# A change to a kernel

A Trainium2 kernel in raw Bass. Each change is traced through the code before it is run; then its result is given, and at the end why.

## The inputs

From the reference program:

~~~python
D_MODEL = 1024
BATCH = 1
SEQ = 512
DEPTH = 1
PLE_DIM = 256
D_FF = 2816
MLA_HEADS = 8
MLA_NOPE = 64
MLA_ROPE = 32
MLA_QK = MLA_NOPE + MLA_ROPE
MLA_V = 64
MLA_Q_RANK = 256
MLA_KV_RANK = 128
ROPE_THETA = 10000.0
DIFF_HEADS = 4
DIFF_QK = 64
DIFF_V = 2 * DIFF_QK
MIX_WIDTH = MLA_HEADS * MLA_V + DIFF_HEADS * DIFF_V
IN_SIZES = (MLA_Q_RANK, MLA_KV_RANK, MLA_ROPE,
            DIFF_HEADS * 2 * DIFF_QK, DIFF_HEADS * 2 * DIFF_QK, DIFF_HEADS * DIFF_V)
N_IN = sum(IN_SIZES)
IN_OFFSETS = [int(v) for v in np.cumsum(IN_SIZES)[:-1]]
Q_BLOCK = 128
EPS = 1e-6
CHUNK = 64
N_META = 16
HEAD_DIM = 64
ROPE_DIM = HEAD_DIM // 4
ROPE_THETA_2 = 500000.0
SB_HEADS = 8
DSA_HEADS = 8
KV_LATENT = 128
NOPE_DIM = HEAD_DIM - ROPE_DIM
IDX_HEADS = 8
IDX_DIM = 64
TOPK_MAX = 256
N_GROUPS = 4
EXP_PER_GROUP = 8
N_EXPERTS = N_GROUPS * EXP_PER_GROUP
TOP_E = 2
D_EXPERT = 512
EXPERT_BLOCK = 128
NORM_EPS = 1e-6
SB_W = SB_HEADS * HEAD_DIM
DSA_W = DSA_HEADS * HEAD_DIM
def setup_inputs(seed=0):
    out = dict(first_inputs(seed))
    for name, value in second_inputs(seed + 1).items():
        if name != "x":
            out[name + "_2"] = value
    return out
def setup_inputs(seed=0):
    import zlib
    import numpy as np
    out = dict(_drawn_inputs(seed))
    spreads = {}
    factors = {'g_ffn1': 2.9,
     'g_q_lat': 8.0,
     'g_kv_lat': 4.904,
     'g_mla_q': 8.0,
     'g_mla_k': 7.337,
     'g_diff_q': 3.609,
     'g_diff_k': 3.032,
     'g_diff_sub': 3.057,
     'g_ffn2': 3.96,
     'g_ple_in': 6.951,
     'b_ple_gate': 6.067,
     'g_ple_out': 3.373,
     'norm_mix_g_2': 3.454,
     'b_group_2': 48.168,
     'b_router_2': 41.064,
     'norm_final_g_2': 8.1,
     'norm_ffn_g_2': 8.0}
    for name, (base, spread) in spreads.items():
        noise = np.random.default_rng([zlib.crc32(name.encode()), seed]).standard_normal(out[name].shape)
        drawn = base * np.exp(spread * noise) if base else spread * noise
        out[name] = __import__('jax').numpy.asarray(drawn.astype(out[name].dtype))
    for name, factor in factors.items():
        out[name] = (out[name] * factor).astype(out[name].dtype)
    return out
~~~

## The kernel

This version passes the check below. Parts that the changes do not touch are left out, as marked.

~~~python
from contextlib import ExitStack
import numpy as np
import concourse.bass as bass
from concourse import mybir
from concourse.bass import ds
F32 = mybir.dt.float32
I32 = mybir.dt.int32
U32 = mybir.dt.uint32
ALU = mybir.AluOpType
ACT = mybir.ActivationFunctionType
# ... lines 11 to 17 stand in the diff
S2 = S1 + META
FF = 2816
FT = FF // P
TOK_TILES = [(0, 128), (128, 128), (256, 128), (384, 128), (512, 16)]
# ... lines 22 to 25 left out
MLA_SCALE = 96 ** -0.5
HEAD_SCALE = 64 ** -0.5
# ... lines 28 to 37 left out
    def psum(self, PS, bank, lo=0, hi=P):
# ... lines 39 to 45 left out
    def matmul(self, nc, PS, bank, lhsT, rhs, start, stop, lo=0, m=P):
        for c in range(self.cuts):
            last = nc.tensor.matmul(PS[lo:lo + m, bank + c, 0:self.n], lhsT,
                                    rhs[:, c * self.n:(c + 1) * self.n], start=start, stop=stop)
        return last
G1 = Geometry(S1, 1)
G2 = Geometry(S2, 2)
class Seen:
    def __init__(self):
        self.n = 0
    def after(self, k=1):
        self.n += k
        return self.n
class Ring:
    def __init__(self):
        self.next, self.loads, self.uses = 0, [0, 0], [0, 0]
    def chunk(self, dmas=1):
        s = self.next
        self.next ^= 1
        self.loads[s] += 16 * dmas
        self.uses[s] += 1
        return s, self.loads[s], self.uses[s]
    def looped(self, i, k, dmas=1):
        s = self.next ^ k
        return s, i * (16 * dmas) + (self.loads[s] + 16 * dmas), i + (self.uses[s] + 1)
    def loop_over(self, count, dmas=1):
        for s in range(2):
            self.loads[s] += 16 * dmas * count
            self.uses[s] += count
SHAPE_CONSTS = (("ident", P), ("tri", P), ("before", P), ("strict", P), ("negdiag", P), ("bd64", P), ("bd32", P),
# ... lines 76 to 81 left out
def gain_columns(inputs):
# ... lines 83 to 87 left out
    for x in ("q", "k"):
        gain = np.asarray(inputs["g_mla_" + x])[0]
        got[f"mla_{x}_nope"], got[f"mla_{x}_rope"] = columns(gain[:64], 2), columns(gain[64:], 4)
    bias = np.concatenate([np.asarray(inputs["b_group_2"])[0], np.asarray(inputs["b_router_2"])[0]])
    got["router_bias"] = np.tile(bias[None], (P, 1))
    for n, _ in GAINS[-4:]:
# ... lines 94 to 119 left out
    c["c_cos1"] = np.tile(np.cos(ang).T, (4, 1)).astype(f)
    c["c_sin1"] = np.tile(np.sin(ang).T, (4, 1)).astype(f)
# ... lines 122 to 148 left out
def program(nc, I, out, dbg=None, stop=99):
    ctx = ExitStack()
    with ctx:
        HT0, XN0, WS0, CONST0 = 0, 4224, 8448, 14592
        WORK0, WORDS = 16512, 53200
        M = ctx.enter_context(nc.sbuf_tensor("M", [P, WORDS], F32))
        PS = ctx.enter_context(nc.psum_tensor("PS", [P, 8, 512], F32))
        def at(off, *shape, rows=(0, P), dt=None):
            size = int(np.prod(shape))
            assert off + size <= WORDS, (off, size)
            ap = M[rows[0]:rows[1], off:off + size]
            if dt is not None:
                ap = ap.bitcast(dt)
            if len(shape) == 2:
                return ap.rearrange("p (a b) -> p a b", b=shape[1])
            if len(shape) == 3:
                return ap.rearrange("p (a b c) -> p a b c", b=shape[1], c=shape[2])
            return ap
        hT = at(HT0, KD, S2)
        h1 = hT[:, :, META:S2]
        xnT = at(XN0, KD, S2)
        slots = [at(WS0 + 3072 * s, 3072) for s in range(2)]
        def slot(s, off, *shape):
            return at(WS0 + 3072 * s + off, *shape)
# ... lines 173 to 177 left out
        C = {n: const(w) for n, w in SHAPE_CONSTS}
# ... lines 179 to 182 left out
        ones, lam_tmp, neg_lam, eps_col = const(P), const(8), const(1), const(1)
        def sem(name):
            return ctx.enter_context(nc.semaphore(name))
        consts_in = sem("consts_in")
        ones_set = sem("ones_set")
        stage_done = sem("stage_done")
        w_ready = [sem(f"w_ready{s}") for s in range(2)]
        w_used = [sem(f"w_used{s}") for s in range(2)]
        out_done = sem("out_done")
        WORKERS = 4
        stage_no = {}
        def stage(eng, name):
            n = stage_no[name] = stage_no.get(name, 0) + 1
            eng.drain().then_inc(stage_done, 1)
            eng.wait_ge(stage_done, WORKERS * n)
# ... lines 198 to 205 left out
        def sems(*names):
            return [sem(n) for n in names]
# ... lines 208 to 214 left out
        credits = [(w_used[0], 1), (w_used[1], 1), (tp_free, 2), (ffh_ready, 2), (acc_free, 2)]
        rings = {e: Ring() for e in ("pe", "act", "dve", "pool", "sp")}
# ... lines 217 to 219 left out
        def after(e, s, k=1):
            count(e, s)
            return seen[e][id(s)].after(k)
# ... lines 223 to 225 left out
        LN = "natural_log"
        def norm_pe(pe, G):
            for a in range(KD):
                pe.wait_ge(sq_ready, after("pe", sq_ready))
                last = G.matmul(nc, PS, 6, ones, xnT[:, a, 0:G.T], a == 0, a == KD - 1)
            last.then_inc(ss_ready, 1)
        def norm_act(act, G, src):
            for a in range(KD):
                nc.scalar.activation(xnT[:, a, 0:G.T], src[:, a, :], ACT.Square).then_inc(sq_ready, 1)
            nc.scalar.preload_act_table_set(LN)
            act.wait_ge(ss_ready, after("act", ss_ready))
            nc.scalar.activation(G.row(lnv[:, 0:G.T]), G.psum(PS, 6), ACT.Ln, bias=eps_col, scale=1.0 / D)
            act.drain()
            nc.scalar.activation(rstd[:, 0:G.T], lnv[:, 0:G.T], ACT.Exp, scale=-0.5).then_inc(rstd_ready, 1)
        def norm_dve(dve, G, src, gain, dest=None, signal=True):
            dest = xnT if dest is None else dest
            dve.wait_ge(rstd_ready, after("dve", rstd_ready))
            for a in range(KD):
                last = nc.vector.scalar_tensor_tensor(dest[:, a, 0:G.T], src[:, a, :], gain[:, a:a + 1],
                                                      rstd[:, 0:G.T], ALU.mult, ALU.mult)
                if signal:
                    last.then_inc(xn_ready, 1)
# ... lines 248 to 270 left out
        def residual_dve(dve, scale):
            ring = rings["dve"]
            with dve.Fori(0, KD // 2) as i:
                for k in range(2):
                    s, ready, use = ring.looped(i, k)
# ... lines 276 to 282 left out
        def ffn_sp(sp, gate, up, down):
            ring = rings["sp"]
            with sp.Fori(0, FT // 2) as i:
                for k in range(2):
                    s, ready, use = ring.looped(i, k, 2)
# ... lines 288 to 293 left out
        def ffn_pe(pe):
# ... lines 295 to 298 left out
            with pe.Fori(0, FT // 2) as i:
                for k in range(2):
                    s, ready, use = ring.looped(i, k, 2)
# ... lines 302 to 325 left out
        def ffn_dve(dve):
            ring, base = rings["dve"], count("dve", sg_ready)
            with dve.Fori(0, FT // 2) as i:
                for k in range(2):
                    s, ready, use = ring.looped(i, k, 2)
# ... lines 331 to 340 left out
        def load_pe(pe):
# ... lines 342 to 344 left out
            for a in range(KD):
                pe.wait_ge(tp_free, after("pe", tp_free))
# ... lines 347 to 349 left out
        def load_dve(dve):
            nc.vector.memset(ones, 1.0)
            nc.vector.memset(eps_col, EPS).then_inc(ones_set, 1)
            for a in range(KD):
                dve.wait_ge(tp_ready, after("dve", tp_ready))
                nc.vector.tensor_copy(h1[:, a, :], PS[:, a % 2, :]).then_inc(tp_free, 1)
        cos1, sin1 = at(WORK0, S1), at(WORK0 + 512, S1)
        QT, KT = at(WORK0 + 1024, 8, S1), at(WORK0 + 5120, 8, S1)
        V1 = at(WORK0 + 9216, 4, S1)
        QD, KDf = at(WORK0 + 11264, 4, S1), at(WORK0 + 13312, 4, S1)
        VD = at(WORK0 + 15360, 4, S1)
        qlat, kvlat, krope = at(WORK0 + 17408, 2, S1), at(WORK0 + 18432, S1), at(WORK0 + 18944, S1)
        SQ, RS = at(WORK0 + 19456, 4, S1), at(WORK0 + 21504, 4, S1)
        T1, T2 = at(WORK0 + 23552, 2, S1), at(WORK0 + 24576, 2, S1)
# ... lines 364 to 376 stand in the diff
            for c, (cols, parts) in enumerate(((256, ((0, 0, P), (1, P, P))), (160, ((2, 0, P), (3, P, 32))))):
                s, ready, use = ring.chunk()
                pe.wait_ge(w_ready[s], ready)
                w = slot(s, 0, KD, cols)
                for bank, lo, m in parts:
                    for a in range(KD):
                        if bank == 0:
                            pe.wait_ge(xn_ready, tiles + a + 1)
# ... lines 385 to 399 stand in the diff
                act.wait_ge(w_used[s], use + 1)
                for t, m in tiles:
# ... lines 402 to 422 stand in the diff
                                               ALU.mult, ALU.mult)
            nc.vector.scalar_tensor_tensor(kvlat, PS[:, 2, :], g["g_kv_lat"], RS[:, 2, :], ALU.mult, ALU.mult)
            nc.vector.scalar_tensor_tensor(krope[0:32, :], PS[0:32, 3, :], g["mla_k_rope"][0:32], RS[0:32, 3, :],
# ... lines 426 to 607 stand in the diff
                sp.dma_start(slot(s, 0, KD, 256), w_in[:, :, 1440 + 256 * c:1696 + 256 * c]).then_inc(w_ready[s], 16)
        PM1, PTM, OSM = at(WORK0 + 17408, 3, S1), at(WORK0 + 18944, 3, S1), at(WORK0 + 20480, 2, S1)
        BIASD = at(WORK0 + 21504, 4, 896)
        XD, PTD, OSD = at(WORK0 + 25088, 6, S1), at(WORK0 + 28160, 3, S1), at(WORK0 + 29696, 2, S1)
        MNEG, MSUM, MREC = at(WORK0 + 33728, 32), at(WORK0 + 33760, 32), at(WORK0 + 33792, 32)
        DMIN, DSUM, DREC, DMIX = (at(WORK0 + 33824 + 32 * k, 32) for k in range(4))
        s_ready, nm_ready, p_ready, pt_ready, pt_copied, m_av, m_os = sems(
# ... lines 615 to 625 left out
        def mla_heads_pe(pe):
# ... lines 627 to 642 left out
            def values(n):
# ... lines 644 to 825 left out
        def sub_pe(pe):
            for h in range(4):
                pe.wait_ge(n_sq, h + 1)
                nc.tensor.matmul(PS[:, h, :], ones, SQ[:, h, :], start=True, stop=True).then_inc(n_ss, 1)
        def sub_act(act):
            for h in range(4):
                nc.scalar.activation(SQ[:, h, :], mixT[:, 4 + h, 0:S1], ACT.Square).then_inc(n_sq, 1)
            nc.scalar.preload_act_table_set(LN)
            for h in range(4):
                act.wait_ge(n_ss, h + 1)
                nc.scalar.activation(RS[:, h, :], PS[:, h, :], ACT.Ln, bias=eps_col, scale=1.0 / P)
            act.drain()
            for h in range(4):
                nc.scalar.activation(RS[:, h, :], RS[:, h, :], ACT.Exp, scale=-0.5).then_inc(n_rs, 1)
        def sub_dve(dve):
            nc.vector.tensor_scalar(stat[:, 20:21], g["g_diff_sub"], 1.0 - LAMBDA_INIT, None, ALU.mult)
            dve.drain()
            for h in range(4):
                dve.wait_ge(n_rs, h + 1)
                nc.vector.scalar_tensor_tensor(mixT[:, 4 + h, 0:S1], mixT[:, 4 + h, 0:S1], stat[:, 20:21],
                                               RS[:, h, :], ALU.mult, ALU.mult)
        def mix1_sp(sp):
# ... lines 848 to 885 stand in the diff
            residual_dve(dve, 1.0); stage(dve, "dve")
        prow, pT = at(WORK0, 4, 256), at(WORK0 + 1024, 2, S1)
        pproj, pgate = at(WORK0 + 2048, KD, S1), at(WORK0 + 6144, 2, S1)
        pterm = at(WORK0 + 7168, 2, S1)
        pload, pt_proj, pt_projfree, pgate_ready = sems("pload", "pt_proj", "pt_projfree", "pgate_ready")
        ptp, ptp_out = sems("ptp", "ptp_out")
        credits += [(pt_projfree, 2)]
        def ple_sp(sp):
            ring = rings["sp"]
            sp.wait_ge(stage_done, WORKERS * PLE_STAGE)
            sp.dma_start(prow, I["p"][0].rearrange("(t p) d -> p t d", p=P)).then_inc(pload, 16)
            s, ready, use = ring.chunk()
            sp.wait_ge(w_used[s], use)
            sp.dma_start(slot(s, 0, 2, D), I["w_ple_proj"].rearrange("(a p) n -> p a n", p=P)).then_inc(w_ready[s], 16)
            residual_sp(sp, "w_ple_gate", KD)
        def ple_pe(pe):
# ... lines 902 to 908 left out
            s, ready, use = ring.chunk()
# ... lines 910 to 923 left out
        def ple_act(act):
# ... lines 925 to 929 left out
            with act.Fori(0, KD // 2) as i:
                for k in range(2):
                    s, ready, use = ring.looped(i, k)
                    act.wait_ge(w_used[s], use + 1)
                    act.wait_ge(pgate_free, i * 2 + (k + 1))
                    nc.scalar.activation(pgate[:, k:k + 1, :], PS[:, 4 + k:5 + k, :], ACT.Sigmoid,
                                         bias=g["b_ple_gate"][:, ds(i * 2 + k, 1)]).then_inc(pgate_ready, 1)
# ... lines 937 to 967 left out
        VA = at(WORK0 + 5280, 5, S1)
# ... lines 969 to 1166 left out
        def spans(kt, lo=None):
# ... lines 1168 to 1533 left out
        def gates_sp(sp):
            ring = rings["sp"]
            with sp.Fori(0, 4) as i:
                for k in range(2):
                    s, ready, use = ring.looped(i, k, 4)
# ... lines 1539 to 1545 left out
        def gates_pe(pe):
            ring = rings["pe"]
            with pe.Fori(0, 4) as i:
                for k in range(2):
                    s, ready, use = ring.looped(i, k, 4)
# ... lines 1551 to 1572 left out
        def gates_dve(dve):
            ring = rings["dve"]
            with dve.Fori(0, 4) as i:
                for k in range(2):
                    s, ready, use = ring.looped(i, k, 4)
# ... lines 1578 to 1589 left out
        wo_in, hn_ready, hn_free = sems("wo_in", "hn_ready", "hn_free")
# ... lines 1591 to 1603 left out
        def out_act(act):
            for n, (t, lo, w, half) in enumerate(HN_JOBS):
                act.wait_ge(hn_ready, n + 1)
                nc.scalar.activation(HN[0:w, t, 512 * half:512 * half + 512], PS[0:w, n % 2, :], ACT.Copy).then_inc(hn_free, 1)
# ... lines 1608 to 1614 stand in the diff
                nc.gpsimd.memset(t, 0.0)
            pool.drain().then_inc(zeroed, 1)
            proj2_pool(pool); stage(pool, "pool")
# ... lines 1618 to 1621 left out
        def mix2_pe(pe):
            norm_pe(pe, G2); proj2_pe(pe); stage(pe, "pe")
# ... lines 1624 to 1679 left out
        rw_in, ss_set, rs5, un_ready, u_stored = sems("rw_in", "ss_set", "rs5", "un_ready", "u_stored")
        ut_ready, ut_out, lg_ready = sems("ut_ready", "ut_out", "lg_ready", )
        ge_in, ge_out, ex_in, ex_out = sems("ge_in", "ge_out", "ex_in", "ex_out")
        e_onehot, e_counted, slots_ready, buf_ready = sems("e_onehot", "e_counted", "slots_ready", "buf_ready")
        w1_in, w3_in, w2_in = ([sem(f"{n}{k}") for k in range(2)] for n in ("w1_in", "w3_in", "w2_in"))
        g_in, y_st = sems("g_in", "y_st")
        x_tp, x_cp, h_one, h_done, h_silu, h_mul, h_tp, h_cp, y_done, y_cp = sems(
            "x_tp", "x_cp", "h_one", "h_done", "h_silu", "h_mul", "h_tp", "h_cp", "y_done", "y_cp")
        comb_in, frs, fout = [sem(f"comb_in{t}") for t in range(5)], sem("frs"), sem("fout")
        gfin_in, rows_stored, y_zeroed = sems("gfin_in", "rows_stored", "y_zeroed")
        hsum = sem("hsum")
        credits += [(ut_out, 2)]
        ZERO = at(WORK0 + 12800, D)
        def zero_rows_pool(pool):
            nc.gpsimd.memset(ZERO, 0.0)
            pool.drain()
            for c in range(2):
                lo = (BASE + 8 * c) * P
                pool.dma_start(y_dram[lo:lo + 8 * P, :].rearrange("(c p) d -> p c d", p=P),
# ... lines 1699 to 1705 stand in the diff
        def route_act(act):
            act.wait_ge(ss_set, 1)
            act.dma_start(u_dram[S2:S2 + 1, :], CMP[0:1, 0:D]).then_inc(u_stored, 16)
            for t, (lo, w) in enumerate(TOK_TILES):
                nc.scalar.activation(JUNK[0:w], HN[0:w, t, :], ACT.Square, accum_out=C5["ss"][0:w, t:t + 1])
                act.drain()
            nc.scalar.activation(C5["rs"], C5["ss"], ACT.Ln, bias=eps_col, scale=1.0 / D)
            act.drain()
            nc.scalar.activation(C5["rs"], C5["rs"], ACT.Exp, scale=-0.5).then_inc(rs5, 1)
# ... lines 1715 to 1718 left out
            nc.scalar.activation(GE, GE, ACT.Exp).then_inc(ge_out, 1)
            act.wait_ge(ex_in, 1)
            nc.scalar.activation(C5["ex"], C5["ex"], ACT.Exp).then_inc(ex_out, 1)
# ... lines 1722 to 1739 left out
                    nc.tensor.matmul(PS[:, 0, 32 * t:32 * t + 32], C["before"] if b == t else ones, ES[:, b, :],
                                     start=b == 0, stop=b == t)
# ... lines 1742 to 1751 left out
        def route_dve(dve):
# ... lines 1753 to 1774 left out
            G, EG = LG[:, :, 0:4], LG[:, :, 4:36].rearrange("p t (g e) -> p t g e", g=4)
# ... lines 1776 to 1866 left out
        def experts_sp(sp):
            def pair(i, experts):
# ... lines 1869 to 1874 left out
                sp.wait_ge(y_done, i)
                for k in range(2):
                    sp.dma_start(W2B[k], expert("w2_2", experts[k], 4)).then_inc(w2_in[k], 16)
            for k in range(2):
# ... lines 1879 to 1890 stand in the diff
                                      for k in range(2)])
        def expert(name, e, tiles):
            w = I[name][e:e + 1] if isinstance(e, int) else I[name][ds(e, 1)]
            return w.rearrange("o (p a) n -> p (o a) n", p=P)
        credits += [(x_tp, 1), (h_mul, 1), (y_cp, 1), (y_st, 1)]
        def experts_pool(pool):
            def gather(b):
                nc.gpsimd.tensor_copy(IDX, BT[:, b:b + 1] if isinstance(b, int) else BT[:, ds(b, 1)])
# ... lines 1899 to 1956 left out
        def experts_act(act):
            nc.scalar.preload_act_table_set(SILU)
            pairs = pairs_of(act)
# ... lines 1960 to 2010 left out
                nc.vector.scalar_tensor_tensor(CG[2 * t][0:w], HN[0:w, t, :], C5["rs"][0:w, t:t + 1], GFIN[0:w],
                                               ALU.mult, ALU.mult).then_inc(fout, 1)
        def final_act(act):
            for t, (lo, w) in enumerate(TOK_TILES):
                act.wait_ge(hsum, t + 1)
                nc.scalar.activation(JUNK[0:w], HN[0:w, t, :], ACT.Square, accum_out=C5["ss"][0:w, t:t + 1])
                act.drain()
                nc.scalar.activation(C5["rs"][0:w, t:t + 1], C5["ss"][0:w, t:t + 1], ACT.Ln, bias=eps_col[0:w],
                                     scale=1.0 / D)
                act.drain()
                nc.scalar.activation(C5["rs"][0:w, t:t + 1], C5["rs"][0:w, t:t + 1], ACT.Exp, scale=-0.5).then_inc(frs, 1)
        OUT_DMAS = 5
# ... lines 2023 to 2029 stand in the diff
                first = META if t == 0 else 0
                if out is not None:
                    sp.dma_start(out[0, lo + first - META:lo + w - META, :], CG[2 * t][first:w]).then_inc(out_done, 16)
# ... lines 2033 to 2054 left out
        def _(pool):
# ... lines 2056 to 2064 left out
        def _(pe):
# ... lines 2066 to 2076 left out
        def _(act):
# ... lines 2078 to 2088 left out
        def _(dve):
# ... lines 2090 to 2101 left out
        def _(sp):
# ... lines 2103 to 2125 left out
    I = {n: nc.dram_tensor(n, a.shape, F32, kind="ExternalInput").ap() for n, a in arrays.items()}
# ... lines 2127 to 2135 left out
    for name, width in (("w_q_up", 96), ("w_kv_up", 128)):
# ... lines 2137 to 2143 left out
~~~

## The check

Each version is built for the chip and then run in the instruction-level simulator with its race detector on. The run must end, and the outputs must be finite and agree with the reference within bounds. A version can fail by a data race, a semaphore race, a deadlock, NaN or inf, wrong values, a read of memory that it has not written, or a refusal by the build. The simulator fills memory that was never written with NaN and refuses most reads of bytes that still belong to an earlier tile. The race detector takes semaphore waits and drains, with what follows from them, as order. Queue order serves between TensorE's matmuls and transposes, except in the row-tile case below; on another engine it does not order a compute instruction's write after an earlier compute instruction's read, whatever the distance. It also counts as data races, when nothing orders them, two engines on one PSUM bank and 32-partition quadrant, reads included; two matmuls from different row tiles of one tiling mode into one bank and quadrant; and two Pool instructions in which different Q7 cores both read or both write the same 16 partitions, the cores being counted from each operand's start partition. A wait on an engine's compute instruction covers its earlier compute instructions. Most reads of SBUF or PSUM bytes last written under another tensor's name are refused, padding included.

## Change 1, to the kernel above

~~~diff
--- before.py
+++ after.py
@@ -11,7 +11,7 @@
 AX = mybir.AxisListType.X
 P = 128
 D = 1024
-PLE_STAGE = 9
+PLE_STAGE = 8
 KD = D // P
 S1 = 512
 META = 16
@@ -364,13 +364,31 @@
         dist = at(WORK0 + 32768, 896)
         stat = at(WORK0 + 33664, 64)
         mixT = xnT
+        WQ, WKV = at(WORK0 + 27648, 2, 768), at(WORK0 + 29184, D)
+        T3 = at(WORK0 + 30208, 2, S1)
         lat_sq, lat_ss, lat_rs, lat_x, lat_rot = sems("lat_sq", "lat_ss", "lat_rs", "lat_x", "lat_rot")
         j_proj, j_sq, j_ss, j_rs, j_x, j_rot, j_out = sems("j_proj", "j_sq", "j_ss", "j_rs", "j_x", "j_rot", "j_out")
-        v_ready, v_free = sems("v_ready", "v_free")
-        tables_in = sem("tables_in")
-        credits += [(j_out, 2), (v_free, 2)]
-        LAT = ((0, 0, P, 256), (2, 2, P, 128), (3, 3, 32, 32))
-        def lat_pe(pe):
+        v_ready, v_free, tables_in, wqkv_in = sems("v_ready", "v_free", "tables_in", "wqkv_in")
+        lam_dot, lam_exp = sems("lam_dot", "lam_exp")
+        LAT = ((0, 4, (0, P), 256), (2, 5, (0, P), 128), (3, 3, (32, 64), 32))
+        def diff_pair(h):
+            return [dict(kind="d", h=h, gain=g[f"g_diff_{'qk'[k]}"], groups="bd64", width=64,
+                         dests=[(0, P, (KDf if k else QD)[:, h, :])]) for k in range(2)]
+        def query_jobs(pairs):
+            return [dict(kind="q", lo=P * n, gain=g["mla_q_nope"], groups="bd64", width=64,
+                         dests=[(0, 64, QT[0:64, 2 * n, :]), (64, P, QT[0:64, 2 * n + 1, :])]) for n in pairs]
+        def key_jobs(pairs):
+            return [dict(kind="k", lo=P * n, gain=g["mla_k_nope"], groups="bd64", width=64,
+                         dests=[(0, 64, KT[0:64, 2 * n, :]), (64, P, KT[0:64, 2 * n + 1, :])]) for n in pairs]
+        def rope_jobs():
+            return [dict(kind="q", lo=512 + P * n, gain=g["mla_q_rope"], groups="bd32", width=32, rope=True,
+                         dests=[(32 * m, 32 * m + 32, QT[64:96, 4 * n + m, :]) for m in range(4)]) for n in range(2)]
+        ROUNDS = [diff_pair(0), diff_pair(1), query_jobs((0, 1)), query_jobs((2, 3)), diff_pair(2), rope_jobs(),
+                  key_jobs((0, 1)), diff_pair(3), key_jobs((2, 3))]
+        ROPE_ROUND = 5
+        def round_bank(r):
+            return (6, 0, 2)[r % 3]
+        def proj1_pe(pe):
             ring = rings["pe"]
             tiles = count("pe", xn_ready)
             after("pe", xn_ready, KD)
@@ -385,15 +403,89 @@
                         last = nc.tensor.matmul(PS[0:m, bank, :], w[:, a, lo:lo + m], xnT[:, a, 0:S1],
                                                 start=a == 0, stop=a == KD - 1)
                 last.then_inc(w_used[s], 1)
+            chunk_of = {}
+            def project(r, k):
+                job = ROUNDS[r][k]
+                bank = round_bank(r) + k
+                if r >= 3:
+                    pe.wait_ge(j_out, 2 * (r - 3) + k + 1)
+                elif r > 0:
+                    pe.wait_ge(lat_x, 1)
+                if job["kind"] == "d":
+                    if k == 0:
+                        chunk_of[r] = ring.chunk()
+                        s, ready, _ = chunk_of[r]
+                        pe.wait_ge(w_ready[s], ready)
+                    s, ready, _ = chunk_of[r]
+                    for a in range(KD):
+                        last = nc.tensor.matmul(PS[:, bank, :], slot(s, k * KD * P, KD, P)[:, a, :], xnT[:, a, 0:S1],
+                                                start=a == 0, stop=a == KD - 1)
+                else:
+                    pe.wait_ge(wqkv_in, 32)
+                    pe.wait_ge(lat_x, 1)
+                    if job["kind"] == "q":
+                        for a in range(2):
+                            last = nc.tensor.matmul(PS[:, bank, :], WQ[:, a, job["lo"]:job["lo"] + P], qlat[:, a, :],
+                                                    start=a == 0, stop=a == 1)
+                    else:
+                        last = nc.tensor.matmul(PS[:, bank, :], WKV[:, job["lo"]:job["lo"] + P], kvlat, start=True,
+                                                stop=True)
+                last.then_inc(j_proj, 1)
+            def sums(r):
+                if r > 0:
+                    pe.wait_ge(j_rs, 2 * r)
+                if r == ROPE_ROUND + 1:
+                    pe.wait_ge(j_out, 2 * r)
+                for k, job in enumerate(ROUNDS[r]):
+                    pe.wait_ge(j_sq, 2 * r + k + 1)
+                    last = nc.tensor.matmul(PS[:, 4 + k, :], C[job["groups"]], SQ[:, 2 * (r % 2) + k, :], start=True,
+                                            stop=True)
+                    if k == 0 and r in chunk_of:
+                        last.then_inc(w_used[chunk_of[r][0]], 1)
+                last.then_inc(j_ss, 1)
+            project(0, 0)
             pe.wait_ge(lat_sq, 4)
             nc.tensor.matmul(PS[:, 4, :], ones, SQ[:, 0, :], start=True, stop=False)
             nc.tensor.matmul(PS[:, 4, :], ones, SQ[:, 1, :], start=False, stop=True)
             nc.tensor.matmul(PS[:, 5, :], ones, SQ[:, 2, :], start=True, stop=True)
-            nc.tensor.matmul(PS[0:32, 6, :], ones[0:32, 0:32], SQ[0:32, 3, :], start=True, stop=True).then_inc(lat_ss, 1)
+            nc.tensor.matmul(PS[32:64, 3, :], ones[0:32, 0:32], SQ[0:32, 3, :], start=True, stop=True).then_inc(lat_ss, 1)
+            project(0, 1)
             pe.wait_ge(lat_x, 1)
-            nc.tensor.matmul(PS[0:32, 7, :], C["rot32"][0:32, 0:32], krope[0:32, :],
+            nc.tensor.matmul(PS[64:96, 3, :], C["rot32"][0:32, 0:32], krope[0:32, :],
                              start=True, stop=True).then_inc(lat_rot, 1)
-        def lat_act(act):
+            for r in range(len(ROUNDS)):
+                if r + 1 < len(ROUNDS):
+                    if r + 1 == 2:
+                        pe.wait_ge(lat_done, 1)
+                    for k in range(2):
+                        project(r + 1, k)
+                sums(r)
+                if r == ROPE_ROUND:
+                    for k in range(2):
+                        pe.wait_ge(j_x, k + 1)
+                        nc.tensor.matmul(PS[:, 4 + k, :], C["rot32"], T1[:, k, :], start=True,
+                                         stop=True).then_inc(j_rot, 1)
+            for t in range(4):
+                bank = round_bank(9 + t // 2) + t % 2
+                pe.wait_ge(j_out, 2 * (6 + t // 2) + t % 2 + 1)
+                nc.tensor.matmul(PS[:, bank, :], kvlat[:, t * P:(t + 1) * P], WKV[:, 512:1024], start=True,
+                                 stop=True).then_inc(v_ready, 1)
+            chunks = [ring.chunk() for c in range(2)]
+            for t in range(4):
+                bank = round_bank(11 + t // 2) + t % 2
+                if t < 2:
+                    pe.wait_ge(j_out, 16 + t + 1)
+                else:
+                    pe.wait_ge(v_free, t - 1)
+                for c, (s, ready, _) in enumerate(chunks):
+                    pe.wait_ge(w_ready[s], ready)
+                    for a in range(KD):
+                        last = nc.tensor.matmul(PS[:, bank, 256 * c:256 * c + 256], xnT[:, a, t * P:(t + 1) * P],
+                                                slot(s, 0, KD, 256)[:, a, :], start=a == 0, stop=a == KD - 1)
+                last.then_inc(v_ready, 1)
+            for s, _, _ in chunks:
+                pe.drain().then_inc(w_used[s], 1)
+        def proj1_act(act):
             ring = rings["act"]
             for tiles in (((0, P), (1, P)), ((2, P), (3, 32))):
                 s, ready, use = ring.chunk()
@@ -402,21 +494,62 @@
                     nc.scalar.activation(SQ[0:m, t, :], PS[0:m, t, :], ACT.Square).then_inc(lat_sq, 1)
             nc.scalar.preload_act_table_set(LN)
             act.wait_ge(lat_ss, 1)
-            for n, (buf, bank, m, width) in enumerate(LAT):
-                nc.scalar.activation(RS[0:m, buf, :], PS[0:m, 4 + n, :], ACT.Ln, bias=eps_col[0:m], scale=1.0 / width)
+            for buf, bank, (lo, hi), width in LAT:
+                nc.scalar.activation(RS[0:hi - lo, buf, :], PS[lo:hi, bank, :], ACT.Ln, bias=eps_col[lo:hi],
+                                     scale=1.0 / width)
             act.drain()
-            for buf, bank, m, width in LAT:
-                last = nc.scalar.activation(RS[0:m, buf, :], RS[0:m, buf, :], ACT.Exp, scale=-0.5)
+            for buf, bank, (lo, hi), width in LAT:
+                last = nc.scalar.activation(RS[0:hi - lo, buf, :], RS[0:hi - lo, buf, :], ACT.Exp, scale=-0.5)
             last.then_inc(lat_rs, 1)
-        def lat_dve(dve):
+            act.wait_ge(lam_dot, 1)
+            nc.scalar.activation(lam_tmp[:, 2:4], lam_tmp[:, 0:2], ACT.Exp).then_inc(lam_exp, 1)
+            def squares(r):
+                for k in range(2):
+                    act.wait_ge(j_proj, 2 * r + k + 1)
+                    if k == 0 and r >= 2:
+                        act.wait_ge(j_ss, r - 1)
+                    nc.scalar.activation(SQ[:, 2 * (r % 2) + k, :], PS[:, round_bank(r) + k, :],
+                                         ACT.Square).then_inc(j_sq, 1)
+            def roots(r):
+                nc.scalar.preload_act_table_set(LN)
+                act.wait_ge(j_ss, r + 1)
+                if r < 2:
+                    act.wait_ge(lat_x, 1)
+                else:
+                    act.wait_ge(j_out, 2 * r - 2)
+                for k, job in enumerate(ROUNDS[r]):
+                    nc.scalar.activation(RS[:, 2 * (r % 2) + k, :], PS[:, 4 + k, :], ACT.Ln, bias=eps_col,
+                                         scale=1.0 / job["width"])
+                act.drain()
+                for k in range(2):
+                    rs = RS[:, 2 * (r % 2) + k, :]
+                    nc.scalar.activation(rs, rs, ACT.Exp, scale=-0.5).then_inc(j_rs, 1)
+            squares(0)
+            for r in range(len(ROUNDS)):
+                if r + 1 < len(ROUNDS):
+                    squares(r + 1)
+                roots(r)
+            for t in range(4):
+                act.wait_ge(v_ready, t + 1)
+                nc.scalar.activation(V1[:, t, :], PS[:, round_bank(9 + t // 2) + t % 2, :], ACT.Copy).then_inc(v_free, 1)
+            for t in range(4):
+                act.wait_ge(v_ready, 4 + t + 1)
+                nc.scalar.activation(VD[:, t, :], PS[:, round_bank(11 + t // 2) + t % 2, :], ACT.Copy)
+            for _ in range(6):
+                ring.chunk()
+        def proj1_dve(dve):
             ring = rings["dve"]
-            ring.chunk(), ring.chunk()
+            for _ in range(8):
+                ring.chunk()
             for n in range(2):
                 nc.vector.tensor_tensor(T1[:, n, 0:64], g[f"lambda_q{n + 1}"], g[f"lambda_k{n + 1}"], ALU.mult)
             dve.drain()
             for n in range(2):
                 nc.vector.reduce_sum(lam_tmp[:, n:n + 1], T1[:, n, 0:64], axis=AX)
             dve.drain().then_inc(lam_dot, 1)
+            for gain in (g["mla_q_nope"], g["mla_q_rope"]):
+                nc.vector.tensor_scalar(gain, gain, MLA_SCALE, None, ALU.mult)
+            dve.drain()
             dve.wait_ge(lat_rs, 1)
             for n in range(2):
                 nc.vector.scalar_tensor_tensor(qlat[:, n, :], PS[:, n, :], g["g_q_lat"][:, n:n + 1], RS[:, 0, :],
@@ -426,182 +559,51 @@
                                            ALU.mult, ALU.mult).then_inc(lat_x, 1)
             dve.wait_ge(lat_rot, 1)
             dve.wait_ge(tables_in, 48)
-            nc.vector.tensor_tensor(T2[0:32, 0, :], PS[0:32, 7, :], sin1[0:32, :], ALU.mult)
+            nc.vector.tensor_tensor(T2[0:32, 0, :], PS[64:96, 3, :], sin1[64:96, :], ALU.mult).then_inc(lat_done, 1)
             nc.vector.tensor_tensor(T1[0:32, 0, :], krope[0:32, :], cos1[0:32, :], ALU.mult)
             dve.drain()
             for h in range(8):
                 nc.vector.tensor_tensor(KT[64:96, h, :], T1[0:32, 0, :], T2[0:32, 0, :], ALU.add)
             dve.wait_ge(lam_exp, 1)
             nc.vector.scalar_tensor_tensor(neg_lam, lam_tmp[:, 3:4], -LAMBDA_INIT, lam_tmp[:, 2:3], ALU.add, ALU.subtract)
-            for gain in (g["mla_q_nope"], g["mla_q_rope"]):
-                nc.vector.tensor_scalar(gain, gain, MLA_SCALE, None, ALU.mult)
-        lam_dot, lam_exp = sems("lam_dot", "lam_exp")
-        def job_pe(pe, jobs, n, end_chunk=None):
-            for k, job in enumerate(jobs):
-                pe.wait_ge(j_out, n + (k + 1))
-                if job.get("load"):
-                    pe.wait_ge(*job["load"])
-                for a, (lhsT, rhs) in enumerate(job["mms"]):
-                    last = nc.tensor.matmul(PS[:, k, :], lhsT, rhs, start=a == 0, stop=a == len(job["mms"]) - 1)
-                last.then_inc(j_proj, 1)
-            for k, job in enumerate(jobs):
-                pe.wait_ge(j_sq, n + (k + 1))
-                nc.tensor.matmul(PS[:, 4 + k, :], job["groups"], SQ[:, k, :], start=True, stop=True).then_inc(j_ss, 1)
-            if jobs[0].get("rope"):
+            dve.drain()
+            for r, jobs in enumerate(ROUNDS):
+                rope = r == ROPE_ROUND
                 for k, job in enumerate(jobs):
-                    pe.wait_ge(j_x, k + 1 + job["rope_no"])
-                    nc.tensor.matmul(PS[:, 6 + k, :], C["rot32"], T1[:, k, :], start=True, stop=True).then_inc(j_rot, 1)
-        def job_act(act, jobs, n):
-            for k, job in enumerate(jobs):
-                act.wait_ge(j_proj, n + (k + 1))
-                nc.scalar.activation(SQ[:, k, :], PS[:, k, :], ACT.Square).then_inc(j_sq, 1)
-            for k, job in enumerate(jobs):
-                nc.scalar.preload_act_table_set(LN)
-                act.wait_ge(j_ss, n + (k + 1))
-                act.wait_ge(j_out, n + (k + 1))
-                nc.scalar.activation(RS[:, k, :], PS[:, 4 + k, :], ACT.Ln, bias=eps_col, scale=1.0 / job["width"])
-                act.drain()
-                nc.scalar.activation(RS[:, k, :], RS[:, k, :], ACT.Exp, scale=-0.5).then_inc(j_rs, 1)
-        def job_dve(dve, jobs, n):
-            for k, job in enumerate(jobs):
-                dve.wait_ge(j_rs, n + (k + 1))
-                dests = [(0, P, T1[:, k, :])] if job.get("rope") else job["dests"]
-                for lo, hi, dest in dests:
-                    bank = PS[lo:hi, k, :] if len(dest.shape) == 2 else PS[lo:hi, k:k + 1, :]
-                    rs = RS[lo:hi, k, :] if len(dest.shape) == 2 else RS[lo:hi, k:k + 1, :]
-                    last = nc.vector.scalar_tensor_tensor(dest, bank, job["gain"][lo:hi], rs, ALU.mult, ALU.mult)
-                last.then_inc(j_x if job.get("rope") else j_out, 1)
-            for k, job in enumerate(jobs):
-                if job.get("rope"):
-                    dve.wait_ge(j_rot, k + 1 + job["rope_no"])
-                    nc.vector.tensor_tensor(T2[:, k, :], PS[:, 6 + k, :], sin1, ALU.mult)
-                    nc.vector.tensor_tensor(SQ[:, 2 + k, :], T1[:, k, :], cos1, ALU.mult)
-                    dve.drain()
-                    for lo, hi, dest in job["dests"]:
-                        last = nc.vector.tensor_tensor(dest, SQ[lo:hi, 2 + k, :], T2[lo:hi, k, :], ALU.add)
-                    last.then_inc(j_out, 1)
-        def mla_jobs(ring):
-            (sq_, rq, uq), (sk, rk, uk) = ring.chunk(), ring.chunk()
-            wq = slot(sq_, 0, 2, 768)
-            wkv = slot(sk, 0, D)
-            jobs = []
-            for pair in range(4):
-                jobs.append(dict(mms=[(wq[:, a, P * pair:P * pair + P],
-                                       qlat[:, a, :]) for a in range(2)], load=(w_ready[sq_], rq),
-                                 groups=C["bd64"], width=64, gain=g["mla_q_nope"],
-                                 dests=[(0, 64, QT[0:64, 2 * pair, :]), (64, P, QT[0:64, 2 * pair + 1, :])]))
-            for quad in range(2):
-                jobs.append(dict(mms=[(wq[:, a, 512 + P * quad:512 + P * quad + P],
-                                       qlat[:, a, :]) for a in range(2)],
-                                 groups=C["bd32"], width=32, gain=g["mla_q_rope"], rope=True, rope_no=0,
-                                 dests=[(32 * m, 32 * m + 32, QT[64:96, 4 * quad + m, :]) for m in range(4)]))
-            for pair in range(4):
-                jobs.append(dict(mms=[(wkv[:, P * pair:P * pair + P],
-                                       kvlat)], load=(w_ready[sk], rk),
-                                 groups=C["bd64"], width=64, gain=g["mla_k_nope"],
-                                 dests=[(0, 64, KT[0:64, 2 * pair, :]), (64, P, KT[0:64, 2 * pair + 1, :])]))
-            return jobs, (sq_, sk), wkv, (uq, uk)
-        MLA_JOBS = 10
-        def v_act(act, dest, n=S1):
-            k = after("act", v_ready)
-            act.wait_ge(v_ready, k)
-            nc.scalar.activation(dest, PS[:, 2 + (k - 1) % 2, 0:n], ACT.Copy).then_inc(v_free, 1)
-        def mla_proj_pe(pe):
-            jobs, (sq_, sk), wkv, _ = mla_jobs(rings["pe"])
-            pe.wait_ge(stage_done, WORKERS * stage_no["pe"])
-            for n in range(0, MLA_JOBS, 2):
-                job_pe(pe, jobs[n:n + 2], n)
-            values = wkv[:, 512:1024]
-            for t in range(4):
-                k = after("pe", v_free)
-                pe.wait_ge(v_free, k)
-                last = nc.tensor.matmul(PS[:, 2 + (k - 1) % 2, :], kvlat[:, t * P:(t + 1) * P], values,
-                                        start=True, stop=True)
-                last.then_inc(v_ready, 1)
-            pe.drain().then_inc(w_used[sq_], 1)
-            pe.drain().then_inc(w_used[sk], 1)
-        def diff_job(i, k, wap):
-            return dict(mms=[(wap[:, a, :], xnT[:, a, 0:S1]) for a in range(KD)], groups=C["bd64"], width=64,
-                        gain=g["g_diff_k"] if k else g["g_diff_q"],
-                        dests=[(0, P, (KDf if k else QD)[:, ds(i, 1), :])])
-        def diff_proj_pe(pe):
-            ring = rings["pe"]
-            with pe.Fori(0, 4) as i:
-                for k in range(2):
-                    s, ready, use = ring.looped(i, k)
-                    pe.wait_ge(w_ready[s], ready)
-                    pe.wait_ge(j_out, i * 2 + (MLA_JOBS + k + 1))
-                    for a in range(KD):
-                        last = nc.tensor.matmul(PS[:, k, :], slot(s, 0, KD, P)[:, a, :], xnT[:, a, 0:S1],
-                                                start=a == 0, stop=a == KD - 1)
-                    last.then_inc(w_used[s], 1)
-                for k in range(2):
-                    pe.wait_ge(j_sq, i * 2 + (MLA_JOBS + k + 1))
-                    nc.tensor.matmul(PS[:, 4 + k, :], C["bd64"], SQ[:, k, :], start=True, stop=True).then_inc(j_ss, 1)
-            ring.loop_over(4)
-            for c in range(2):
-                s, ready, use = ring.chunk()
-                pe.wait_ge(w_ready[s], ready)
-                for t in range(4):
-                    k = after("pe", v_free)
-                    pe.wait_ge(v_free, k)
-                    for a in range(KD):
-                        last = nc.tensor.matmul(PS[:, 2 + (k - 1) % 2, 0:256], xnT[:, a, t * P:(t + 1) * P],
-                                                slot(s, 0, KD, 256)[:, a, :], start=a == 0, stop=a == KD - 1)
-                    last.then_inc(v_ready, 1)
-                pe.drain().then_inc(w_used[s], 1)
-        def diff_proj_act(act):
-            ring = rings["act"]
-            with act.Fori(0, 4) as i:
-                for k in range(2):
-                    s, ready, use = ring.looped(i, k)
-                    act.wait_ge(w_used[s], use + 1)
-                    nc.scalar.activation(SQ[:, k, :], PS[:, k, :], ACT.Square).then_inc(j_sq, 1)
-                for k in range(2):
-                    nc.scalar.preload_act_table_set(LN)
-                    act.wait_ge(j_ss, i * 2 + (MLA_JOBS + k + 1))
-                    act.wait_ge(j_out, i * 2 + (MLA_JOBS + k + 1))
-                    nc.scalar.activation(RS[:, k, :], PS[:, 4 + k, :], ACT.Ln, bias=eps_col, scale=1.0 / 64)
-                    act.drain()
-                    nc.scalar.activation(RS[:, k, :], RS[:, k, :], ACT.Exp, scale=-0.5).then_inc(j_rs, 1)
-            ring.loop_over(4)
-            for c in range(2):
-                ring.chunk()
-                for t in range(4):
-                    v_act(act, VD[:, t, 256 * c:256 * c + 256], 256)
-        def diff_proj_dve(dve):
-            ring = rings["dve"]
-            with dve.Fori(0, 4) as i:
-                for k in range(2):
-                    dve.wait_ge(j_rs, i * 2 + (MLA_JOBS + k + 1))
-                    nc.vector.scalar_tensor_tensor((KDf if k else QD)[:, ds(i, 1), :], PS[:, k:k + 1, :],
-                                                   g["g_diff_k"] if k else g["g_diff_q"], RS[:, k:k + 1, :],
-                                                   ALU.mult, ALU.mult).then_inc(j_out, 1)
-            ring.loop_over(4)
-            ring.chunk(), ring.chunk()
+                    dve.wait_ge(j_rs, 2 * r + k + 1)
+                    for lo, hi, dest in ([(0, P, T1[:, k, :])] if rope else job["dests"]):
+                        last = nc.vector.scalar_tensor_tensor(dest, PS[lo:hi, round_bank(r) + k, :], job["gain"][lo:hi],
+                                                              RS[lo:hi, 2 * (r % 2) + k, :], ALU.mult, ALU.mult)
+                    last.then_inc(j_x if rope else j_out, 1)
+                if rope:
+                    for k, job in enumerate(jobs):
+                        nc.vector.tensor_tensor(T3[:, k, :], T1[:, k, :], cos1, ALU.mult)
+                        dve.wait_ge(j_rot, k + 1)
+                        nc.vector.tensor_tensor(T2[:, k, :], PS[:, 4 + k, :], sin1, ALU.mult)
+                        dve.drain()
+                        for lo, hi, dest in job["dests"]:
+                            last = nc.vector.tensor_tensor(dest, T3[lo:hi, k, :], T2[lo:hi, k, :], ALU.add)
+                        last.then_inc(j_out, 1)
+        lat_done, = sems("lat_done")
         def proj1_sp(sp):
             ring = rings["sp"]
-            sp.wait_ge(stage_done, WORKERS * 2)
-            sp.dma_start(cos1, I["c_cos1"]).then_inc(tables_in, 16)
-            sp.dma_start(sin1, I["c_sin1"]).then_inc(tables_in, 16)
+            sp.dma_start(WQ, I["w_q_up"].rearrange("(a p) n -> p a n", p=P)).then_inc(wqkv_in, 16)
+            sp.dma_start(WKV, I["w_kv_up"]).then_inc(wqkv_in, 16)
             sp.dma_start(dist, I["c_dist"]).then_inc(tables_in, 16)
             w_in = I["w_in"].rearrange("(a p) n -> p a n", p=P)
             for lo, cols in ((0, 256), (256, 160)):
                 s, ready, use = ring.chunk()
                 sp.wait_ge(w_used[s], use)
                 sp.dma_start(slot(s, 0, KD, cols), w_in[:, :, lo:lo + cols]).then_inc(w_ready[s], 16)
-            s, ready, use = ring.chunk()
-            sp.wait_ge(w_used[s], use)
-            sp.dma_start(slot(s, 0, 2, 768), I["w_q_up"].rearrange("(a p) n -> p a n", p=P)).then_inc(w_ready[s], 16)
-            s, ready, use = ring.chunk()
-            sp.wait_ge(w_used[s], use)
-            sp.dma_start(slot(s, 0, D), I["w_kv_up"]).then_inc(w_ready[s], 16)
-            with sp.Fori(0, 4) as i:
-                for k in range(2):
-                    s, ready, use = ring.looped(i, k)
-                    sp.wait_ge(w_used[s], use)
-                    sp.dma_start(slot(s, 0, KD, P), w_in[:, :, ds(i * P + (416 + 512 * k), P)]).then_inc(w_ready[s], 16)
-            ring.loop_over(4)
+            sp.wait_ge(stage_done, WORKERS * 2)
+            sp.dma_start(cos1, I["c_cos1"]).then_inc(tables_in, 16)
+            sp.dma_start(sin1, I["c_sin1"]).then_inc(tables_in, 16)
+            for h in range(4):
+                s, ready, use = ring.chunk(2)
+                sp.wait_ge(w_used[s], use)
+                for k in range(2):
+                    lo = 416 + 512 * k + h * P
+                    sp.dma_start(slot(s, k * KD * P, KD, P), w_in[:, :, lo:lo + P]).then_inc(w_ready[s], 16)
             for c in range(2):
                 s, ready, use = ring.chunk()
                 sp.wait_ge(w_used[s], use)
@@ -848,38 +850,24 @@
             proj1_sp(sp)
             residual_sp(sp, "w_out", KD)
         def mix1_pool(pool):
-            stage(pool, "pool"); stage(pool, "pool")
+            stage(pool, "pool")
             diff_bias_pool(pool); stage(pool, "pool")
             stage(pool, "pool")
             stage(pool, "pool"); stage(pool, "pool")
         def mix1_pe(pe):
-            norm_pe(pe, G1); lat_pe(pe); stage(pe, "pe")
-            mla_proj_pe(pe); diff_proj_pe(pe); stage(pe, "pe")
+            norm_pe(pe, G1); proj1_pe(pe); stage(pe, "pe")
             mla_heads_pe(pe); stage(pe, "pe")
             diff_heads_pe(pe); stage(pe, "pe")
             sub_pe(pe); stage(pe, "pe")
             residual_pe(pe, KD, lambda a: mixT[:, a, 0:S1]); stage(pe, "pe")
         def mix1_act(act):
-            norm_act(act, G1, h1); lat_act(act)
-            act.wait_ge(lam_dot, 1)
-            nc.scalar.activation(lam_tmp[:, 2:4], lam_tmp[:, 0:2], ACT.Exp).then_inc(lam_exp, 1)
-            stage(act, "act")
-            jobs, _, _, _ = mla_jobs(rings["act"])
-            for n in range(0, MLA_JOBS, 2):
-                job_act(act, jobs[n:n + 2], n)
-            for t in range(4):
-                v_act(act, V1[:, t, :])
-            diff_proj_act(act); stage(act, "act")
+            norm_act(act, G1, h1); proj1_act(act); stage(act, "act")
             mla_heads_act(act); stage(act, "act")
             diff_heads_act(act); stage(act, "act")
             sub_act(act); stage(act, "act")
             rings["act"].loop_over(KD // 2); stage(act, "act")
         def mix1_dve(dve):
-            norm_dve(dve, G1, h1, g["g_mix"]); lat_dve(dve); stage(dve, "dve")
-            jobs, _, _, _ = mla_jobs(rings["dve"])
-            for n in range(0, MLA_JOBS, 2):
-                job_dve(dve, jobs[n:n + 2], n)
-            diff_proj_dve(dve); stage(dve, "dve")
+            norm_dve(dve, G1, h1, g["g_mix"]); proj1_dve(dve); stage(dve, "dve")
             mla_heads_dve(dve); stage(dve, "dve")
             diff_heads_dve(dve); stage(dve, "dve")
             sub_dve(dve); stage(dve, "dve")
@@ -1608,7 +1596,7 @@
         def mix2_sp(sp):
             proj2_sp(sp)
             gates_sp(sp)
-            sp.wait_ge(stage_done, WORKERS * 16)
+            sp.wait_ge(stage_done, WORKERS * 15)
             sp.dma_start(WO, I["w_o_2"].rearrange("(a p) n -> p a n", p=P)).then_inc(wo_in, 16)
         def mix2_pool(pool):
             for t in (KRW, WUK):
@@ -1699,7 +1687,7 @@
                                ZERO.unsqueeze(1).to_broadcast([P, 8, D])).then_inc(y_zeroed, 16)
             pool.wait_ge(y_zeroed, 16 * 2)
         def route_sp(sp):
-            sp.wait_ge(stage_done, WORKERS * 17)
+            sp.wait_ge(stage_done, WORKERS * 16)
             sp.dma_start(GROW, I["norm_ffn_g_2"].to_broadcast([P, D])).then_inc(rw_in, 16)
             sp.dma_start(RW[:, :, 0:4], wcols("w_group_2", 0, 4)).then_inc(rw_in, 16)
             sp.dma_start(RW[:, :, 4:36], wcols("w_router_2", 0, 32)).then_inc(rw_in, 16)
@@ -1879,12 +1867,12 @@
                 sp.dma_start(W1B[k], expert("w1_2", BASE * k, KD)).then_inc(w1_in[k], 16)
             for k in range(2):
                 sp.dma_start(W3B[k], expert("w3_2", BASE * k, KD)).then_inc(w3_in[k], 16)
-            sp.wait_ge(stage_done, WORKERS * 18)
+            sp.wait_ge(stage_done, WORKERS * 17)
             for k in range(2):
                 sp.dma_start(W2B[k], expert("w2_2", BASE * k, 4)).then_inc(w2_in[k], 16)
             with sp.Fori(1, BASE - 1) as i:
                 pair(i, (i, i + BASE))
-            sp.wait_ge(stage_done, WORKERS * 19)
+            sp.wait_ge(stage_done, WORKERS * 18)
             last = sp.value_load(PAIRS_I[0:1, 1:2], min_val=1, max_val=SPILL + 1)
             with sp.Fori(0, last) as i:
                 pair(i + (BASE - 1), [sp.value_load(EBI[0:1, k, ds(i, 1)], min_val=0, max_val=EXPERTS - 1)
@@ -2023,7 +2011,7 @@
         def moe_sp(sp):
             route_sp(sp)
             experts_sp(sp)
-            sp.wait_ge(stage_done, WORKERS * 20)
+            sp.wait_ge(stage_done, WORKERS * 19)
             sp.dma_start(GFIN, I["norm_final_g_2"].rearrange("(o n) -> o n", o=1).to_broadcast([P, D])).then_inc(gfin_in, 16)
             for t, (lo, w) in enumerate(TOK_TILES):
                 sp.wait_ge(fout, t + 1)
~~~

### Trace

1. The diff, hunk by hunk.
 - `PLE_STAGE` goes from 9 to 8.
 - New buffers `WQ`, `WKV`, `T3` lie at WORK0+27648, 29184 and 30208. `j_out` and `v_free` lose their credits. `ROUNDS` has nine rounds of two jobs, on banks 6/7, 0/1, 2/3 in rotation.
 - `proj1_pe` replaces three PE functions. It touches rings, `j_*`, `lat_*`, `v_*`, and banks 4/5 for sums.
 - `proj1_act` and `proj1_dve` use SQ and RS in two halves, T1, T2, T3, and the lambda and gain scaling.
 - `proj1_sp` moves WQ, WKV, `dist` and the latent weights before the stage wait. It loads a query/key pair into one slot.
 - The mix1 functions drop one stage, and five later stage constants fall by one.

2. Stage numbers. Mix1 had six stages per worker and now has five: projection, MLA heads, diff heads, sub, residual. Pool's list also has five, with `diff_bias_pool` still in the MLA-heads interval. The constants 9, 16, 17, 18, 19, 20 become 8, 15, 16, 17, 18, 19. They agree.

3. Early loads. WQ and WKV take 27648..30208, T3 ends at 31232, and `dist` begins at 32768, so these do not overlap. RS, T1 and T2 end at 25600. What the earlier stages hold in those words is in left-out lines. The later XD, PTD and OSD overlap only after a stage.

4. Latent banks. `project(0, 0)` writes bank 6, which the norm's Ln read. It follows the latent matmuls, which waited on `xn_ready`, itself after `rstd_ready` from ACT, so it is ordered. The sums for `krope` go to `PS[32:64, 3, :]` and the rotation to `PS[64:96, 3, :]`. The data sits in rows 0..31, so each has its own quadrant. The DVE multiply takes one PSUM and one SBUF input and is legal.

5. Bank reuse. Round 1 (banks 0/1) waits `lat_x >= 1`, after DVE read the latent banks. Round 2 (banks 2/3) waits `lat_done`. Round 3 waits `j_out` 1 and 2, round 0's reads. Round 8 waits `j_out` 11 and 12. Closed by `pe.wait_ge(j_out, 2 * (r - 3) + k + 1)`.

6. SQ and RS halves. `squares(2)` writes SQ 0/1 after `j_ss >= 1`, round 0's sums. `roots(2)` waits `j_out >= 2`, when DVE has finished with RS 0/1. `sums(1)` waits `j_rs >= 2`, after both Ln reads of banks 4/5. The last round, 8, has the same form.

7. Do the rings agree? The SP side takes latent chunks with `ring.chunk()` and each diff pair with `s, ready, use = ring.chunk(2)`, followed by two DMAs, each `.then_inc(w_ready[s], 16)`. PE takes the same pair with `chunk_of[r] = ring.chunk()`, whose default is `dmas=1`. Let slot s stand at L before the projection:
 - Latent chunk: SP reaches L+16, PE waits L+16.
 - `diff_pair(0)`: SP's two DMAs reach L+48, PE waits L+32.
 - `diff_pair(2)` on the same slot: SP reaches L+80, PE waits L+48.
 - V chunk: SP reaches L+96, PE waits L+64.
 The other slot, with `diff_pair(1)` and `diff_pair(3)`, has the same numbers.

8. Is the shortfall closed elsewhere? `project(0, 1)` does not wait again on `w_ready`: `if k == 0:` guards the only such wait. The waits on `lat_sq`, `j_sq` and `lat_x` concern ACT and DVE, which read no `w_ready` here. SP issues both DMAs behind one `sp.wait_ge(w_used[s], use)` with no wait between them. Nothing else orders the second load before PE's reads.

9. What the wait at L+32 means. With L+16 from the latent load already in, sixteen more counts can come from the query load, the key load or a mixture. The Trainium skill's page on DMA says that two DMAs in flight sharing one semaphore can let a wait pass before the earlier has fully landed, and that only the full count means the data is there. So different increments can meet this wait: a semaphore race. The matmuls behind it then read a slot that a load may still be writing.

10. Middle trip: in round 4 the wait L+48 is already met by the first pair's counts, so PE may read the slot before `diff_pair(2)` lands. In the V chunks L+64 is met by part of `diff_pair(2)`. These are races following from the same count, and they come later.

11. Other places. Does `T3` read a finished T1? In the rope round the DVE writes `T1[:, k, :]`, then `T3[:, k, :] = T1 * cos1` runs before `dve.wait_ge(j_rot, k + 1)`. The removed code waited on `j_rot` first. For k=0 no wait or drain lies between the write and this read. The Trainium skill's page on VectorE says its pipeline flush does not make a same-engine read-after-write safe, so this is a second fault, in round 5.

12. Gain scaling is drained before its use. `neg_lam` reads `lam_tmp` after `lam_exp`. `lat_done` is created before the functions are called. The V banks: t=0,1 write 6/7 after `j_out` 13, 14 and t=2,3 write 0/1 after 15, 16. VD takes 2/3 after 17, 18, then 6/7 after `v_free` 1, 2. These hold.

13. Does it hang? PE's `w_ready` counts are too low, never too high. The `uses` counts agree at eight chunks each on SP, PE, ACT and DVE, so no cycle appears from the ring counts.

14. Ranking. The wait of `project(0, 0)` on `w_ready[s]` is met first, and its ambiguity is fixed by the counts on every schedule. The unordered slot reads come directly after it, and the T1 read in round 5. The forecast is a semaphore race on `w_ready`, with a data race as the nearest alternative label.

Verdict before the run: it fails with a semaphore race (chance of passing: 3 in 100).

### Result

The version failed with a semaphore race.

~~~text
SemaphoreRace: PE (I-483) waits for semaphore $103 w_ready0 >= 448, which can be met by SP (I-6560) (incremented it to 448) and also by SP (I-6561) (incremented it to 464): on hardware the wait may pass after either.
~~~

## Trying a fix

Step 7 found it: with L = 416 on w_ready0, PE (I-483) waits for 448 while SP (I-6561) reaches 464. PE must count two DMAs, as SP does. ACT and DVE book the same pairs short; step 11's undrained T1 read is mended too.

~~~diff
--- before.py
+++ after.py
@@ -414,5 +414,5 @@
                 if job["kind"] == "d":
                     if k == 0:
-                        chunk_of[r] = ring.chunk()
+                        chunk_of[r] = ring.chunk(2)
                         s, ready, _ = chunk_of[r]
                         pe.wait_ge(w_ready[s], ready)
@@ -536,10 +536,10 @@
                 act.wait_ge(v_ready, 4 + t + 1)
                 nc.scalar.activation(VD[:, t, :], PS[:, round_bank(11 + t // 2) + t % 2, :], ACT.Copy)
-            for _ in range(6):
-                ring.chunk()
+            for dmas in (2, 2, 2, 2, 1, 1):
+                ring.chunk(dmas)
         def proj1_dve(dve):
             ring = rings["dve"]
-            for _ in range(8):
-                ring.chunk()
+            for dmas in (1, 1, 2, 2, 2, 2, 1, 1):
+                ring.chunk(dmas)
             for n in range(2):
                 nc.vector.tensor_tensor(T1[:, n, 0:64], g[f"lambda_q{n + 1}"], g[f"lambda_k{n + 1}"], ALU.mult)
@@ -577,4 +577,5 @@
                     last.then_inc(j_x if rope else j_out, 1)
                 if rope:
+                    dve.drain()
                     for k, job in enumerate(jobs):
                         nc.vector.tensor_tensor(T3[:, k, :], T1[:, k, :], cos1, ALU.mult)
~~~

PE now waits for 464, so both loads of the pair must land, and the next load of that slot is held by w_used until after this wait. The later pair and V waits shift by the same sums. The drain orders both T1 writes before the T3 products and waits on no other engine, so it adds no cycle. The remaining risk is the early WQ, WKV and dist loads over words whose earlier use is in left-out lines, or another hidden fault. Chance of passing: 84 in 100.

The patched version passed the check.

The run confirms the patched version as a whole, though not on a chip. By the counts, the PE hunk cures the semaphore race. No run tested any of the hunks alone; whether later code reads those load counts rests on left-out lines. The drain gives up the freedom to start the first `T3` product before the second `T1` write finishes, while the `j_rot` overlap stays.

## Why change 1 failed

The rule that decides the case is in the message and in the Trainium skill's page on DMA: two DMAs in flight on one semaphore can together fill a count, and only the full count means that the data landed. Before the change each chunk of the diff loop carried one DMA, so the default of `ring.chunk()` and `ring.looped(i, k)` matched SP on every engine.

On a chip. PE could read a half-landed slot and give wrong values, and `project(0, 1)` has no `w_ready` wait of its own for the key half. That was not run on a chip.

The trace in hindsight. The forecast was right. Step 7 decided it, and step 9 drew the semaphore race from it.

Step 11 is inexact: "For k=0 no wait or drain lies between the write and this read" is false. The second job's `dve.wait_ge(j_rs, 2 * r + k + 1)`, value 12, lies between, as does the second `T1` write. That wait follows ACT's Exp and does not order the first `T1` write, so the doubt under the check's rules stands, unreached in the failing run. The skill's VectorE page reports that one intervening op removed the stale read in its measurement. The patched version closes the gap with `dve.drain()` before the `T3` loop.

Step 3 left the earlier contents of the early-loaded words to left-out lines; the patched version keeps those early loads and passed. The failing run leaves step 10's later races untested.

To carry over. When the number of DMAs in a ring chunk changes, check that every engine waiting on that semaphore advances its load count by the same number of DMAs as the engine that issues them.
